# A change to a kernel

A Trainium2 kernel in raw Bass. Each change is traced through the code before it is run; then its result is given, and at the end why.

## The inputs

From the reference program:

~~~python
D_MODEL = 1024
BATCH = 1
SEQ = 1024
DEPTH = 1
D_MIX = D_MODEL
SB_HEAD_DIM = 64
D_SB = D_MIX // 2
SB_HEADS = D_SB // SB_HEAD_DIM
BLOCK_Q = 128
D_LRU = D_MIX // 4
LRU_BLOCKS = 4
LRU_BLOCK = D_LRU // LRU_BLOCKS
LRU_CONV_WIDTH = 4
LRU_C = 8.0
D_CONF = D_MIX // 4
CONF_CONV_WIDTH = 31
D_IN = 3 * D_SB + 2 * D_LRU + 2 * D_CONF
N_GROUPS = 4
EXPERTS_PER_GROUP = 8
N_EXPERTS = N_GROUPS * EXPERTS_PER_GROUP
TOP_K_FINE = 2
D_EXPERT = D_MODEL // 2
MOE_BLOCK = 256
EPS = 1e-6
DEPTH_2 = 2
GRID_W = 64
CTX_LEN = 256
DEEPNORM_ALPHA = (2 * DEPTH_2) ** 0.25
DEEPNORM_BETA = (8 * DEPTH_2) ** -0.25
LN_EPS = 1e-6
N_EVEN = (DEPTH_2 + 1) // 2
N_ODD = DEPTH_2 // 2
GLA_HEADS = 4
GLA_DK = 64
GLA_DV = 128
GLA_QK_W = GLA_HEADS * GLA_DK
GLA_V_W = GLA_HEADS * GLA_DV
GLA_GATE_RANK = 16
GLA_TAU = 16.0
GLA_CHUNK = 64
MLA_HEADS = 8
MLA_NOPE = 64
MLA_ROPE = 32
MLA_V = 64
MLA_Q_RANK = 256
MLA_KV_RANK = 128
MLA_V_W = MLA_HEADS * MLA_V
MLA_SCALE = (MLA_NOPE + MLA_ROPE) ** -0.5
def setup_inputs(seed=0):
    out = dict(first_inputs(seed))
    for name, value in second_inputs(seed + 1).items():
        if name != "x":
            out[name + "_2"] = value
    return out
def setup_inputs(seed=0):
    import zlib
    import numpy as np
    out = dict(_drawn_inputs(seed))
    spreads = {}
    factors = {'k_norm_g': 2.785,
     'lru_ba': 8.0,
     'lru_bx': 6.201,
     'conf_ln_b': 4.255,
     'conf_pw_b': 2.903,
     'ctx_2': 8.0,
     'c_ctx_2': 4.153,
     'ada_b_2': 5.148,
     'gla_b_2': 8.0,
     'gla_norm_g_2': 8.0,
     'mla_q_norm_g_2': 8.0,
     'mla_w_uq_2': 6.905,
     'mla_kv_norm_g_2': 8.0,
     'sgu_b_2': 4.841}
    for name, (base, spread) in spreads.items():
        noise = np.random.default_rng([zlib.crc32(name.encode()), seed]).standard_normal(out[name].shape)
        drawn = base * np.exp(spread * noise) if base else spread * noise
        out[name] = jnp.asarray(drawn.astype(out[name].dtype))
    for name, factor in factors.items():
        out[name] = (out[name] * factor).astype(out[name].dtype)
    return out
~~~

## The kernel

This version passes the check below. Parts that the changes do not touch are left out, as marked.

~~~python
from contextlib import ExitStack
import concourse.bass as bass
from concourse import mybir
F32 = mybir.dt.float32
F32R = mybir.dt.float32r
I32 = mybir.dt.int32
U32 = mybir.dt.uint32
ALU = mybir.AluOpType
ACT = mybir.ActivationFunctionType
AX = mybir.AxisListType.X
ADD, SUB, MUL, MAX, MIN = ALU.add, ALU.subtract, ALU.mult, ALU.max, ALU.min
EPS = 1e-6
# ... lines 13 to 16 left out
    def up(self, *key):
        self.n += self.step
        assert not Signal.settled or self.count[key] == self.n, (self.sem, key)
        self.count[key] = self.n
        return self.sem, self.step
    def at(self, *key):
        return self.sem, self.count[key] if Signal.settled else self.count.get(key, 0)
# ... lines 24 to 26 left out
    def up(self, *key):
        return self.base.up(self.stage, *key)
    def at(self, *key):
        return self.base.at(self.stage, *key)
# ... lines 31 to 42 left out
    def wait_ge(self, sem, value):
        if value > self.had.get(id(sem), 0):
            self.had[id(sem)] = value
            self.e.wait_ge(sem, value)
# ... lines 47 to 51 left out
        self.banks, self.bank, self.before, self.empty = banks, {}, {}, {}
        self.start()
    def start(self):
        self.at, self.held = {}, {}
    def take(self, key, order):
        n = self.at.get(order, 0)
        self.at[order] = n + 1
# ... lines 59 to 61 left out
        self.before[key] = self.held.get(b)
# ... lines 63 to 118 left out
def build(nc, A, out):
    constants_at = {}
    at = 0
# ... lines 122 to 128 left out
    with ctx:
        MEM = ctx.enter_context(nc.sbuf_tensor("mem", [128, 401 * K4 // 2], F32))
# ... lines 131 to 142 left out
        def mem(kb, shape, p=128):
            n = 1
            for s in shape:
                n *= s
            o = round(kb * K4)
            ap = MEM[0:p, o:o + n]
            if len(shape) == 2:
                ap = ap.rearrange("p (a b) -> p a b", a=shape[0])
            if len(shape) == 3:
                ap = ap.rearrange("p (a b c) -> p a b c", a=shape[0], b=shape[1])
            return ap
# ... lines 154 to 199 left out
        class Pieces:
# ... lines 201 to 237 left out
            def split_scalar(self, p, i):
                kb, _, R, n = self.pieces[i]
                w = R // 2 * n
                p.wait_ge(*self.landed(i))
                for q in range(2):
                    h, _ = self.halves(kb, w, q)
                    p.e.activation(h, mem(kb + 8, [R * n])[:, w * q:w * q + w], ACT.Copy).then_inc(*self.hi_done.up(i, q))
# ... lines 245 to 278 left out
        class Turned:
# ... lines 280 to 352 left out
            def split_scalar(self, p, half=None, cs=range(8)):
                for q, c, m in self.blocks(half, cs):
                    s_ = slice(128 * self.g * q, 128 * self.g * q + 128 * m)
                    src, h = PB.ps(self.name, q, c)[:, 0:128 * m], self.dst.hi[c][:, s_]
                    p.wait_ge(*self.pe.at(q, c))
                    if self.shift is None:
                        o = p.e.activation(h, src, ACT.Copy, scale=self.scale[:, c:c + 1])
                    else:
                        if c % 2 and self.mods:
                            p.wait_ge(*self.dve.at("mod", q, c))
                        else:
                            p.then(p.e.activation(src, src, ACT.Identity, scale=self.scale[:, c:c + 1], bias=self.shift[:, c:c + 1]),
                                   self.act, "mod", q, c)
                        o = p.e.activation(h, src, ACT.Copy)
                    o.then_inc(*self.act.up("hi", q, c))
# ... lines 368 to 438 left out
        def norm1_scalar(p):
# ... lines 440 to 443 left out
            WI.split_scalar(p, 0)
            p.wait_ge(*g1_in.at())
            n1.split_scalar(p, 0)
            WI.split_scalar(p, 1)
# ... lines 448 to 535 left out
        def project_scalar(p, lru, conf):
            for k, (j, half) in enumerate(CU):
                if k == 1:
                    n1.split_scalar(p, 1)
# ... lines 540 to 544 left out
                if k >= 2:
                    WI.split_scalar(p, k)
                run(conf, 6 * (k == 3))
            for j in range(4):
# ... lines 549 to 556 left out
                if j == 2:
                    WI.split_scalar(p, 4)
            p.e.preload_act_table_set(LN_EXP)
            for k, (e, half) in enumerate(QKT):
# ... lines 561 to 569 left out
                if k in SPLIT_AT:
                    WI.split_scalar(p, SPLIT_AT[k])
# ... lines 572 to 1062 left out
            rsqrt(p, NR[3 * half + t], PB.ps("on", half, t), 128 * (j1 - j0), on_act, half, t).then_inc(*on_act.up("r", half, t))
# ... lines 1064 to 1071 left out
                                             ).then_inc(*on_dve.up("y", half, j))
            for t, (j0, j1) in enumerate(GROUPS):
                for j in range(j0, j1):
                    p.wait_ge(*on_act.at("hi", half, j))
                    p.e.tensor_tensor(YL[j][:, s0], yt(j)[:, s0], YH[j][:, s0].bitcast(F32), SUB).then_inc(*on_dve.up("lo", half, j))
        def w_out_tensor(p):
            out_norm_tensor(p, 0)
            p.wait_ge(*wo_dve.at(7))
            for i in range(NT):
                p.wait_ge(*on_dve.at("lo", i // 4, 3))
                for q in range(2):
                    ps = take(p, "wo", i, q)
                    for j in range(8):
                        last = mm3(p, ps[:, :], Y2, WO2_, j, slice(128 * i, 128 * i + 128), slice(512 * q, 512 * q + 512), j == 0, j == 7)
                    last.then_inc(*wo_pe.up(i, q))
                if i == 0:
                    out_norm_tensor(p, 1)
        def w_out_scalar(p):
            out_norm_scalar(p, 0)
            for j in range(6, 8):
                split_wo_scalar(p, j)
            out_norm_scalar(p, 1)
        def w_out_vector(p):
            out_norm_vector(p, 0)
            for j in range(4, 8):
                split_wo_vector(p, j)
            for i in range(NT):
                p.wait_ge(*x_in[i].at("again"))
                for q in range(2):
                    s_ = slice(512 * q, 512 * q + 512)
                    p.wait_ge(*wo_pe.at(i, q))
                    p.e.tensor_tensor(X[:, i, s_], PB.ps("wo", i, q), X[:, i, s_], ADD).then_inc(*wo_dve.up("x", i, q))
                    PB.frees(("wo", i, q), wo_dve.at("x", i, q))
                if i == 0:
                    out_norm_vector(p, 1)
                p.wait_ge(*wo_dve.at("x", i, 1))
                bn_row(p, n2_dve, i, X[:, i, :])
# ... lines 1109 to 1115 stand in the diff
        cond_in, bias_in, ada_out = load("cond_in"), load("ada_bias_in"), load("ada_out")
        ada_pe, ada_act, ada_pool_ = sig("ada_pe"), sig("ada_act"), sig("ada_pool")
        def ada_pool(p):
            p.e.dma_start(cnd[:, 0:8], A["c_2"][0].rearrange("(p c) -> p c", c=8)).then_inc(*cond_in.up("c"))
            p.e.dma_start(cnd[:, 8:16], A["c_ctx_2"].rearrange("(p c) -> p c", c=8)).then_inc(*cond_in.up("all"))
            p.wait_ge(*on_pe.at("sum", 1, 2))
            p.e.memset(SCP, 0.0).then_inc(*ada_pool_.up("zero"))
        def ada_silu(p):
            p.wait_ge(*cond_in.at("all"))
            p.wait_ge(*ada_pool_.at("zero"))
            p.e.activation(SCP[:, :, 0:2], cnd.rearrange("p (m c) -> p c m", m=2), ACT.Silu).then_inc(*ada_act.up("silu"))
        def ada_slot(i):
            return slot_in[{184.5: 104}.get(ADA_AT[i][0], ADA_AT[i][0])]
        def ada_fetch(p, i):
            g, k = i // 4, i % 4
            if i >= 5:
                p.wait_ge(*ada_pe.at(i - 5))
            if i == 5:
                p.wait_ge(*n2_pe.at("t", 0, 7))
                p.wait_ge(*h2_out.at(3))
            for h in range(2):
                dst, n0 = mem(ADA_AT[i][h], [2048]), 2048 * g
                for l, (a, b) in enumerate(((n0, min(n0 + 2048, 3072)), (max(n0, 3072), n0 + 2048))):
                    if a < b:
                        p.e.dma_start(dst[:, a - n0:b - n0],
                                      A["ada_w_2"][l].rearrange("(p c) n -> p c n", c=8)[:, 2 * k + h, a - 3072 * l:b - 3072 * l]
                                      ).then_inc(*ada_slot(i).up("ada", i, h, l))
        def ada_landed(i):
            return ada_slot(i).at("ada", i, 1, 0 if i < 4 else 1)
        def ada_sync(p):
# ... lines 1146 to 1151 stand in the diff
            for i in range(2, 12):
                ada_fetch(p, i)
        def ada_tensor(p, i0, i1):
            for i in range(i0, i1):
                g, k = i // 4, i % 4
                ps = take_bank(p, 5 + g, "ada", g) if k == 0 else PB.ps("ada", g)
                if k == 0:
                    p.wait_ge(*ada_act.at("silu"))
                    p.wait_ge(*bias_in.at())
                    for j in range(4):
                        n = 4 * g + j
                        mm(p, ps[32 * j:32 * j + 32, :], cst("ident")[0:12, n:n + 1].broadcast_to([12, 32]), BIA, True, False)
                p.wait_ge(*ada_landed(i))
                for h in range(2):
                    for j in range(4):
                        last = mm(p, ps[32 * j:32 * j + 32, :], SCP[:, 2 * k + h, :], mem(ADA_AT[i][h], [2048])[:, 512 * j:512 * j + 512],
                                  False, k == 3 and h == 1)
                last.then_inc(*ada_pe.up(i))
        def ada_rows(p, g):
            p.wait_ge(*ada_pe.at(4 * g + 3))
            p.then(p.e.activation(ARW[g], PB.ps("ada", g), ACT.Copy), ada_act, "rows", g)
            PB.frees(("ada", g), ada_act.at("rows", g))
            for j in range(4):
                n = 4 * g + j
                p.e.dma_start(ada_d[n // 6, :, 512 * (n % 6):512 * (n % 6) + 512], ARW[g][32 * j:32 * j + 2, :]).then_inc(*ada_out.up(n))
        h2d = nc.dram_tensor("h2d", [T, D], F32).ap()
        y2d = nc.dram_tensor("y2d", [2 * T, D], F32).ap()
        H2T = mem(128, [8, T])
        WR = mem(33, [8, 36])
        G2R = mem(196, [1024])
        H2 = [mem(kb, [D]) for kb in (112, 116, 120, 124, 96, 100, 104, 108)]
        LT = mem(60, [512])
        FEW = (0, 1, 2, 3, 4)
        wr_in, g2_in, h2_out, h2_rest_out = load("wr_in"), load("g2_in"), load("h2_out"), load("h2_rest_out")
        n2_pe, n2_act, n2_dve = sig("n2_pe"), sig("n2_act"), sig("n2_dve")
        def norm2_sync(p):
# ... lines 1188 to 1194 stand in the diff
            p.e.tensor_tensor(sq8, sq8, mvv[:, :, 1], ADD).then_inc(*n2_dve.up("ms"))
            p.wait_ge(*n2_act.at("rs"))
            p.wait_ge(*g2_in.at())
            for q in range(2):
                for j in range(4):
                    i = 4 * q + j
                    if i == 6:
                        p.wait_ge(*ada_pe.at(1))
                    p.e.scalar_tensor_tensor(H2[i], X[:, i, :], rs8[:, i:i + 1], G2R, MUL, MUL).then_inc(*n2_dve.up("h", i))
                for c in range(1, 8, 2):
                    p.wait_ge(*n2_pe.at("t", q, c))
                    p.e.tensor_copy(H2T[:, c, 512 * q:512 * q + 512], PB.ps("h2", q, c)).then_inc(*n2_dve.up("t", q, c))
                    PB.frees(("h2", q, c), n2_dve.at("t", q, c))
        def norm2_scalar(p):
            ada_silu(p)
            p.e.preload_act_table_set(LN_EXP)
            p.wait_ge(*n2_dve.at("ms"))
            rsqrt(p, rs8, sq8, 1, n2_act, "rs").then_inc(*n2_act.up("rs"))
            for q in range(2):
                for j in range(4):
                    i = 4 * q + j
                    p.wait_ge(*n2_dve.at("h", i))
                    p.e.dma_start(h2d[128 * i:128 * i + 128, :], H2[i]).then_inc(*(h2_rest_out if q else h2_out).up(i))
                for c in range(0, 8, 2):
                    p.wait_ge(*n2_pe.at("t", q, c))
                    p.e.activation(H2T[:, c, 512 * q:512 * q + 512], PB.ps("h2", q, c), ACT.Copy).then_inc(*n2_act.up("t", q, c))
                    PB.frees(("h2", q, c), n2_act.at("t", q, c))
            p.wait_ge(*n2_pe.at("logits"))
            p.e.activation(LT[0:36, :], PB.ps("logits")[0:36, :], ACT.Copy)
            p.e.activation(LT[64:100, :], PB.ps("logits")[64:100, :], ACT.Copy).then_inc(*n2_act.up("logits"))
            PB.frees(("logits",), n2_act.at("logits"))
        def norm2_tensor(p):
            ada_tensor(p, 0, 2)
            for q in range(2):
                for c in range(8):
                    ps = take(p, "h2", q, c, order=FEW)
                    for j in range(4):
# ... lines 1232 to 1238 stand in the diff
                for q in range(2):
                    p.wait_ge(*(n2_dve if c % 2 else n2_act).at("t", q, c))
                    last = mm(p, ps[64 * q:64 * q + 36, :], WR[:, c, :], H2T[:, c, 512 * q:512 * q + 512], c == 0, c == 7)
            last.then_inc(*n2_pe.up("logits"))
            p.wait_ge(*n2_act.at("logits"))
            for i in range(NT):
                q0 = 64 * (i // 4)
                ps = PB.ps("tokens", i // 4) if i % 4 else take(p, "tokens", i // 4, order=FEW)
# ... lines 1247 to 1253 stand in the diff
            for s in shape:
                n *= s
            ap = mem(rt_at[0], list(shape))
            rt_at[0] += n / 256
            return ap
        rt_pe, rt_act, rt_dve = sig("rt_pe"), sig("rt_act"), sig("rt_dve")
        L = tmp(8, 36)
        LC, LF = L[:, :, 0:4], L[:, :, 4:36]
        i4 = cst("iota")[:, 0:4].unsqueeze(1).broadcast_to([128, 8, 4])
        i32_ = cst("iota")[:, 0:32].unsqueeze(1).broadcast_to([128, 8, 32])
        x4, x1, x2 = tmp(8), tmp(8), tmp(8)
        mc, ec, oc, sc, wg_ = tmp(8), tmp(8, 4), tmp(8, 4), tmp(8), tmp(8)
        mask, pen, LM = tmp(8, 32), tmp(8, 32), tmp(8, 32)
        m1, m2, o1, o2 = tmp(8), tmp(8), tmp(8, 32), tmp(8, 32)
        G1, G2 = small(8), small(8)
        e2, s2 = tmp(8), tmp(8)
        OO, PR, TOT = tmp(8, 32), tmp(8, 32), tmp(32)
        NV, NVI, CN, ON, BO = tmp(32), tmp(32), tmp(32), tmp(32), tmp(32)
        PO, OV, PS_ = tmp(8, 32), tmp(8, 32), tmp(8, 2)
        EB, EF = tmp(15, 32), tmp(16)
        EI = small(16).bitcast(I32)
        SLOT, BLK, RH, SL = tmp(16), tmp(16), mem(56, [16, NBLK]), mem(34.5, [16, 128])
        ROW, TOK = tmp(NBLK), tmp(NBLK)
        TABS = small(2 * NBLK).bitcast(I32)
        TAB, TROW = TABS[:, 0:NBLK], TABS[:, NBLK:2 * NBLK]
        def onehot(p, o, i, v, n, iota, idx, *key):
            p.then(p.e.tensor_tensor(o, i, bcast(v, n), ALU.is_equal), rt_dve, "eq", *key)
            p.then(p.e.tensor_scalar(o, o, -64.0, 64.0, MUL, ADD), rt_dve, "far", *key)
            p.then(p.e.tensor_tensor(o, o, iota, ADD), rt_dve, "at", *key)
            p.then(p.e.tensor_reduce(idx, o, AX, MIN), rt_dve, "first", *key)
            p.then(p.e.tensor_tensor(o, iota, bcast(idx, n), ALU.is_equal), rt_dve, "hot", *key)
        def whole(p, o, i, n, *key):
            p.then(p.e.tensor_scalar(o, i, 1.0 / n, -0.5 * (n - 1) / n, MUL, ADD), rt_dve, "middle", *key)
            p.then(p.e.tensor_scalar(o, o, 12582912.0, None, ADD), rt_dve, "rounded", *key)
            p.then(p.e.tensor_scalar(o, o, 12582912.0, None, SUB), rt_dve, "whole", *key)
        def router_vector(p):
# ... lines 1290 to 1339 left out
            p.then(e.tensor_tensor(OV, OV, BO.unsqueeze(1).broadcast_to([128, 8, 32]), MUL), rt_dve, "moved")
            p.then(e.tensor_tensor(PO, PO, OV, ADD), rt_dve, "slot")
            p.then(e.tensor_tensor(PO, PO, cst("eidx").unsqueeze(1).broadcast_to([128, 8, 32]), ADD), rt_dve, "place")
            for k, o in enumerate((o1, o2)):
                p.then(e.tensor_tensor(OV, PO, o, MUL), rt_dve, "of", k)
                p.then(e.tensor_reduce(PS_[:, :, k], OV, AX, ADD), rt_dve, "pos", k)
            place_ = PS_.rearrange("p a b -> p (a b)")
            whole(p, BLK, place_, 128, "block")
            e.scalar_tensor_tensor(SLOT, BLK, -128.0, place_, MUL, ADD).then_inc(*rt_dve.up("slot in block"))
            p.then(e.tensor_tensor(RH, cst("iota")[:, 0:NBLK].unsqueeze(1).broadcast_to([128, 16, NBLK]),
                                   BLK.unsqueeze(2).broadcast_to([128, 16, NBLK]), ALU.is_equal), rt_dve, "in block")
            e.tensor_tensor(RH, RH, cst("row").unsqueeze(2).broadcast_to([128, 16, NBLK]), MUL).then_inc(*rt_dve.up("row in block"))
            p.wait_ge(*rt_dve.at("slot in block"))
            for i in range(4):
                s_ = slice(4 * i, 4 * i + 4)
                e.tensor_tensor(SL[:, s_, :], cst("iota").unsqueeze(1).broadcast_to([128, 4, 128]),
                                SLOT[:, s_].unsqueeze(2).broadcast_to([128, 4, 128]), ALU.is_equal).then_inc(*rt_dve.up("in slot", i))
            io15 = cst("iota")[:, 0:15].unsqueeze(2).broadcast_to([128, 15, 32])
            p.then(e.tensor_tensor(EB, NVI.unsqueeze(1).broadcast_to([128, 15, 32]), io15, ALU.is_le), rt_dve, "eb")
            p.then(e.tensor_reduce(EF[:, 0:15], EB, AX, ADD), rt_dve, "ef")
            p.then(e.tensor_scalar(EF[:, 0:15], EF[:, 0:15], 31.0, None, MIN), rt_dve, "ef31")
            p.then(e.tensor_copy(EF[:, 15:16], NVI[:, 31:32]), rt_dve, "en")
            e.tensor_copy(EI, EF).then_inc(*rt_dve.up("ei"))
        def table_vector(p):
            p.wait_ge(*rt_pe.at("tab"))
            ps = PB.ps("tab")[:, 0:NBLK]
            p.then(p.e.tensor_scalar(ROW, ps, 0.0, 8192.0, ALU.is_equal, MUL), rt_dve, "none")
            p.then(p.e.scalar_tensor_tensor(ROW, ps, -1.0, ROW, ADD, ADD), rt_dve, "row")
            PB.frees(("tab",), rt_dve.at("row"))
            whole(p, TOK, ROW, 2, "token")
            p.e.tensor_copy(TAB, TOK).then_inc(*rt_dve.up("tab"))
            p.e.tensor_copy(TROW, ROW).then_inc(*rt_dve.up("rows"))
            for i in range(3):
                WE.split_vector(p, i)
        def router_scalar(p):
            p.wait_ge(*rt_dve.at("ec"))
# ... lines 1376 to 1382 stand in the diff
            p.wait_ge(*rt_dve.at("oo"))
            mm(p, ps[:, 0:256], cst("sltu"), OO.rearrange("p a b -> p (a b)"), True, False)
            p.wait_ge(*rt_dve.at("pr", 7))
            mm(p, ps[:, 0:256], cst("ones"), PR.rearrange("p a b -> p (a b)"), False, True).then_inc(*rt_pe.up("pos"))
            ps = take(p, "tot", order=FEW)
            p.wait_ge(*rt_dve.at("tot"))
            mm(p, ps[:, 0:32], cst("ones"), TOT, True, True).then_inc(*rt_pe.up("tot"))
        def table_tensor(p):
            ps = take(p, "tab", order=FEW)
            for i in range(16):
                p.wait_ge(*rt_dve.at("row in block"))
                p.wait_ge(*rt_dve.at("in slot", i // 4))
                last = mm(p, ps[:, 0:NBLK], SL[:, i, :], RH[:, i, :], i == 0, i == 15)
            last.then_inc(*rt_pe.up("tab"))
# ... lines 1397 to 1404 stand in the diff
        for e in range(NEXP):
            turns += [(e, UW), (e + 1, GW), (e, DW)]
        slots = [RING[i % len(RING)] for i in range(6 * NEXP)]
        slots[-3], slots[-2] = slots[-2], slots[-3]
        pieces, place = [], {}
        for e, (nm, c, n) in turns:
            if e < NEXP:
                for q in range(2):
                    r = slice(c // 2 * q, c // 2 * q + c // 2)
                    place[nm, e, q] = len(pieces)
                    pieces.append((slots[len(pieces)], [(A[nm][0, e].rearrange("(p c) n -> p c n", c=c)[:, r, :], 0, n)],
                                   c // 2, n))
        WE = Pieces("experts", pieces, slot_in)
        XGB = [mem(196, [1024]), mem(192, [1024])]
        XTB = [mem(40, [8, 128]), mem(44, [8, 128])]
        SGB = [mem(48, [512]), mem(50, [512])]
        HDB = [mem(52, [512]), mem(54, [512])]
        HTB = [mem(56, [4, 128]), mem(58, [4, 128])]
        YBE = [mem(60, [1024]), mem(184, [1024])]
        XH = [[rounded(o + 2 * q, 512) for q in range(4)] for o in (40, 176)]
        HH = [[rounded(o + 2 * q, 512) for q in range(2)] for o in (56, 188)]
        rows_in = [load("rows0_in"), load("rows1_in")]
        y_out = [load("y0_out"), load("y1_out")]
        moe_pe, moe_act, moe_dve, moe_pool = sig("moe_pe"), sig("moe_act"), sig("moe_dve"), sig("moe_pool")
        def cols(parts, n):
            return [x[:, 128 * c:128 * c + 128] for x in parts for c in range(n)]
        def experts_sync(p):
            first = {0: [n2_pe.at("t", 1, 7), h2_rest_out.at(7)], 1: [ada_pe.at(7)], 2: [ada_pe.at(8)],
                     3: [ada_pe.at(10)], 4: [n2_pe.at("logits")], 5: [n2_pe.at("logits")], 6: [ada_pe.at(9)]}
            for i in range(len(pieces)):
                WE.fetch(p, i, *first.get(i, []))
                if i == len(pieces) // 2:
                    p.wait_ge(*rt_dve.at("rows"))
                    p.wait_ge(*rt_dve.at("ei"))
                    p.wait_ge(*ada_out.at(11))
                    p.e.dma_start(CXR, A["ctx_2"][0].rearrange("(t p) d -> p t d", p=128)).then_inc(*ctx_in.up())
        def gather(p, n):
            k = n % 2
            if n >= 2:
                p.wait_ge(*moe_pe.at("x", n - 2, 1))
            p.wait_ge(*moe_pool.at(k))
            p.e.indirect_dma_start(out=XGB[k], out_offset=None, in_=h2d,
                                   in_offset=bass.IndirectOffsetOnAxis(ap=TAB[:, n:n + 1].bitcast(U32), axis=0),
                                   bounds_check=T - 1, oob_is_err=False).then_inc(*rows_in[k].up(n))
        def scatter(p, n):
            k = n % 2
            p.wait_ge(*rt_dve.at("rows"))
            p.wait_ge(*moe_act.at("y", n, 1))
            p.e.indirect_dma_start(out=y2d, out_offset=bass.IndirectOffsetOnAxis(ap=TROW[:, n:n + 1].bitcast(U32), axis=0),
                                   in_=YBE[k], in_offset=None, bounds_check=2 * T - 1, oob_is_err=False).then_inc(*y_out[k].up(n))
        def experts_pool(p):
            p.wait_ge(*rt_dve.at("tab"))
# ... lines 1457 to 1462 stand in the diff
                p.wait_ge(*moe_dve.at("hd", e - 2))
                gather(p, e)
                scatter(p, e - 2)
            scatter(p, NEXP - 2)
            p.wait_ge(*moe_pe.at("gu", NEXP - 1, 1, 1))
            moves_pool(p, (2, 3, 4, 5))
            scatter(p, NEXP - 1)
        def experts_tensor(p):
            turn_tensor(p, 0)
            product_tensor(p, 0, 0, None)
            for e in range(NEXP):
                product_tensor(p, e, 1, (lambda: turn_tensor(p, e + 1)) if e + 1 < NEXP else None)
                if e + 1 < NEXP:
                    product_tensor(p, e + 1, 0, lambda: turn_hidden_tensor(p, e))
                else:
                    turn_hidden_tensor(p, e)
                    nC.turn_tensor(p, 0, CTX_ORDER[0:4], order=TURN_BANKS)
                down_tensor(p, e)
        def turn_tensor(p, n):
            k = n % 2
            p.wait_ge(*rows_in[k].at(n))
            for q in range(2):
                ps = take_bank(p, q, "x", n, q)
                for c in range(4):
                    last = p.e.transpose(ps[:, 128 * c:128 * c + 128], XGB[k][:, 4 * q + c::8], cst("ident"))
                last.then_inc(*moe_pe.up("x", n, q))
        def product_tensor(p, n, v, middle):
            hi, lo = cols(XH[n % 2][0:2], 4), cols(XH[n % 2][2:4], 4)
            for q in range(2):
                i = place[("exp_w_gate", "exp_w_up")[v], n, q]
                if q == 0:
                    ps = take_bank(p, 2 + v, "gu", n, v)
                    p.wait_ge(*moe_dve.at("x", n, 1))
                p.wait_ge(*WE.lo_done.at(i, 1))
                x = Two(hi[4 * q:4 * q + 4], lo[4 * q:4 * q + 4])
                for c in range(4):
                    last = mm3(p, ps[:, :], x, WE.two[i], c, slice(0, 128), slice(0, 512), q + c == 0, q == 1 and c == 3)
                last.then_inc(*moe_pe.up("gu", n, v, q))
                WE.frees(i, moe_pe.at("gu", n, v, q))
                if q == 0 and middle is not None:
                    middle()
        def turn_hidden_tensor(p, n):
            ps = take_bank(p, 4, "h", n)
            p.wait_ge(*moe_dve.at("hd", n))
            for j in range(4):
                last = p.e.transpose(ps[:, 128 * j:128 * j + 128], HDB[n % 2][:, j::4], cst("ident"))
            last.then_inc(*moe_pe.up("h", n))
        def down_tensor(p, n):
            h, l = HH[n % 2]
            pss = [take_bank(p, 5 + o, "y", n, o) for o in range(2)]
            p.wait_ge(*moe_dve.at("h", n))
            for q in range(2):
                i = place["exp_w_down", n, q]
                p.wait_ge(*WE.lo_done.at(i, 1))
                x = Two(cols([h], 4)[2 * q:2 * q + 2], cols([l], 4)[2 * q:2 * q + 2])
                for o in range(2):
                    for j in range(2):
                        last = mm3(p, pss[o][:, :], x, WE.two[i], j, slice(0, 128), slice(512 * o, 512 * o + 512),
                                   q + j == 0, q == 1 and j == 1)
                    last.then_inc(*moe_pe.up("y", n, q, o))
                WE.frees(i, moe_pe.at("y", n, q, 1))
        def ahead_scalar(p, i):
            if i + 3 < len(pieces):
                WE.split_scalar(p, i + 3)
        def ahead_vector(p, i):
# ... lines 1528 to 1537 stand in the diff
                product_scalar(p, e, 1, (lambda: turn_scalar(p, e + 1)) if e + 1 < NEXP else None)
                if e + 1 < NEXP:
                    product_scalar(p, e + 1, 0, lambda: turn_hidden_scalar(p, e))
                else:
                    context_norm_scalar(p)
                    turn_hidden_scalar(p, e)
                    WV.split_scalar(p, 1)
                    nC.split_scalar(p, 0, CTX_ORDER[0:4])
                for q in range(2):
                    ahead_scalar(p, place["exp_w_down", e, q])
                    if q:
                        down_scalar(p, e)
        def turn_scalar(p, n):
            for q in range(2):
                p.wait_ge(*moe_pe.at("x", n, q))
                if n >= 2:
                    p.wait_ge(*moe_pe.at("gu", n - 2, 1, 1))
                p.e.activation(XH[n % 2][q], PB.ps("x", n, q), ACT.Copy).then_inc(*moe_act.up("x", n, q))
        def product_scalar(p, n, v, middle):
            for q in range(2):
                ahead_scalar(p, place[("exp_w_gate", "exp_w_up")[v], n, q])
                if q == 0 and middle is not None:
                    middle()
            if v == 0:
                p.wait_ge(*moe_pe.at("gu", n, 0, 1))
                if n >= 2:
                    p.wait_ge(*moe_dve.at("hd", n - 2))
                p.e.activation(SGB[n % 2], PB.ps("gu", n, 0), ACT.Silu).then_inc(*moe_act.up("silu", n))
                PB.frees(("gu", n, 0), moe_act.at("silu", n))
        def turn_hidden_scalar(p, n):
            p.wait_ge(*moe_pe.at("h", n))
            if n >= 2:
                p.wait_ge(*moe_pe.at("y", n - 2, 1, 1))
            p.e.activation(HH[n % 2][0], PB.ps("h", n), ACT.Copy).then_inc(*moe_act.up("h", n))
        def down_scalar(p, n):
            k = n % 2
            if n >= 2:
                p.wait_ge(*y_out[k].at(n - 2))
            for o in range(2):
                p.wait_ge(*moe_pe.at("y", n, 1, o))
# ... lines 1578 to 1584 stand in the diff
                if e == NEXP - 6:
                    context_stats_vector(p)
                product_vector(p, e, 1, (lambda: turn_vector(p, e + 1)) if e + 1 < NEXP else None)
                if e + 1 < NEXP:
                    product_vector(p, e + 1, 0, lambda: turn_hidden_vector(p, e))
                else:
                    turn_hidden_vector(p, e)
                for q in range(2):
                    ahead_vector(p, place["exp_w_down", e, q])
        def turn_vector(p, n):
            for q in range(2):
                l = XH[n % 2][2 + q]
                p.wait_ge(*moe_act.at("x", n, q))
                if n >= 2:
                    p.wait_ge(*moe_pe.at("gu", n - 2, 1, 1))
                p.e.tensor_tensor(l, PB.ps("x", n, q), XH[n % 2][q].bitcast(F32), SUB).then_inc(*moe_dve.up("x", n, q))
                PB.frees(("x", n, q), moe_dve.at("x", n, q))
        def product_vector(p, n, v, middle):
            for q in range(2):
                ahead_vector(p, place[("exp_w_gate", "exp_w_up")[v], n, q])
                if q == 0 and middle is not None:
                    middle()
            if v == 1:
                if n == NEXP - 1:
                    nC.center_vector(p)
                p.wait_ge(*moe_pe.at("gu", n, 1, 1))
# ... lines 1611 to 1616 stand in the diff
                    nC.norm_vector(p)
        def turn_hidden_vector(p, n):
            h, l = HH[n % 2]
            p.wait_ge(*moe_act.at("h", n))
            if n >= 2:
                p.wait_ge(*moe_pe.at("y", n - 2, 1, 1))
            p.e.tensor_tensor(l, PB.ps("h", n), h.bitcast(F32), SUB).then_inc(*moe_dve.up("h", n))
            PB.frees(("h", n), moe_dve.at("h", n))
        ov_pe, ov_act, ov_dve, ov_pool = sig("ov_pe"), sig("ov_act"), sig("ov_dve"), sig("ov_pool")
        ov_rows = [load("ov_rows0_in"), load("ov_rows1_in")]
        ov_w = [load("ov_gate_in"), load("ov_up_in"), load("ov_down_in")]
        ov_y = [load("ov_y0_out"), load("ov_y1_out")]
        OVW = [mem(72, [8, 512]), mem(126, [8, 512]), mem(88, [4, 1024])]
        XGO = [mem(188, [1024]), mem(142, [1024])]
        def overflow(p, name, body):
            p.wait_ge(*rt_dve.at("ei"))
            blocks = p.e.value_load(EI[0:1, 15:16], min_val=0, max_val=15)
            p.wait_ge(*moe_pe.at("y", NEXP - 1, 1, 1))
            p.wait_ge(*moe_act.at("y", NEXP - 1, 1))
            for k in range(2):
                p.wait_ge(*y_out[k].at(NEXP - 2 + k))
            had = dict(p.had)
            with p.e.If(blocks > 0):
                body(p)
                p.wait_ge(*ov_pe.at("y", NOV - 1, 1))
                for k in range(2):
                    p.wait_ge(*ov_y[k].at(NOV - 1 - (NOV - 1 - k) % 2))
                p.e.nop()
            p.had = had
        def overflow_sync(p):
            for b in range(NOV):
                if b:
                    p.wait_ge(*ov_pe.at("y", b - 1, 1))
                expert = p.e.value_load(EI[0:1, b:b + 1], min_val=0, max_val=31)
                for v, (nm, c, n) in enumerate((GW, UW, DW)):
                    p.e.dma_start(OVW[v], A[nm][0, bass.ds(expert, 1)].rearrange("a (p c) n -> p (a c) n", c=c)
                                  if not isinstance(p.e, Still) else None).then_inc(*ov_w[v].up(b))
# ... lines 1654 to 1753 left out
        def moves_pool(p, tiles_):
            for i in tiles_:
                p.e.tensor_copy(XC[i], X[:, i, :]).then_inc(*moe_pool.up("moved", i))
        def combine_vector(p, i):
            for q in range(2):
                if q:
                    p.wait_ge(*cb_dve.at(2 * i))
                elif i >= 2:
                    p.wait_ge(*moe_pool.at("moved", i))
# ... lines 1763 to 1790 left out
        def mods_pool(p):
# ... lines 1792 to 1796 left out
            p.wait_ge(*ada_out.at(11))
# ... lines 1798 to 1828 left out
        def context_scalar(p):
            nC.split_scalar(p, 0, CTX_ORDER[4:8])
            WV.split_scalar(p, 0)
            for i in range(2):
                values_out(p, i)
        def even_norms_vector(p):
            for k in range(4):
# ... lines 1836 to 1841 left out
                p.wait_ge(*moe_pool.at("moved", 7))
            nL.split_vector(p, 3)
        def even_norms_scalar(p):
            p.e.preload_act_table_set(LN_EXP)
            for k in range(4):
                nL.stats_scalar(p, k)
                nL.norm_scalar(p, k)
                nL.split_scalar(p, k, range(4))
# ... lines 1850 to 1852 left out
                nL.split_scalar(p, k, range(4, 8))
# ... lines 1854 to 2000 left out
        def even_scalar(p, norms):
            even_elementwise(p, "scalar", WV.split_scalar, norms, gla_ahead_scalar(p))
# ... lines 2003 to 2801 left out
        class Post:
# ... lines 2803 to 2819 left out
            def rows_sync(self, p):
                l = self.layer
                p.wait_ge(*ada_out.at(11))
# ... lines 2823 to 2839 left out
            def split_scalar(self, p):
                self.before(p)
                for j in range(8):
                    if j not in self.made[0]:
                        self.hi_y(p, j)
                for j in range(8):
                    if j not in self.made[1]:
                        self.hi_w(p, j)
# ... lines 2848 to 3045 left out
        def odd_scalar(p):
            nO.split_scalar(p, 0, range(1, 2))
            WD.split_scalar(p, 0)
            nO.split_scalar(p, 0, range(2, 4))
            nO.stats_scalar(p, 1)
            WD.split_scalar(p, 1)
            nO.norm_scalar(p, 1)
            nO.split_scalar(p, 0, range(4, 8))
            nO.split_scalar(p, 1, range(4))
            for i in range(8):
                if i == 4:
                    nO.split_scalar(p, 1, range(4, 8))
# ... lines 3058 to 3060 left out
                if i == 5:
                    WD.split_scalar(p, 2)
# ... lines 3063 to 3065 left out
            for n, (name, j0) in enumerate(CHANNELS):
# ... lines 3067 to 3069 left out
                for j, half in JH:
# ... lines 3071 to 3079 left out
                    if (j, half) == (0, 1):
                        WD.split_scalar(p, 3 + n)
                    if n == 7 and (j, half) == (1, 0):
                        WD.split_scalar(p, 11)
# ... lines 3084 to 3102 left out
        def beside_post0_scalar(p):
            def beside(i):
                if i == 5:
                    nO.stats_scalar(p, 0)
                elif i == 6:
                    nO.norm_scalar(p, 0)
                    nO.split_scalar(p, 0, range(1))
# ... lines 3110 to 3243 left out
        od = out[0].rearrange("(t p) d -> p t d", p=128)
        out_done = load("out_done")
        def out_sync(p):
            for i in range(NT):
                for s_ in post1.columns(i):
                    p.wait_ge(*post1.done(i, s_))
                    p.e.dma_start(od[:, i, s_], post1.x(i)[:, s_]).then_inc(*out_done.up(i, s_.start))
            p.wait_ge(*out_done.at(7, 512))
            kept(p)
            p.wait_ge(*h2_out.at(3))
            p.wait_ge(*h2_rest_out.at(7))
            p.wait_ge(*ada_out.at(11))
            for k in range(2):
                p.wait_ge(*y_out[k].at(NEXP - 2 + k))
        def sync(e):
            p = On(e)
            prologue_sync(p)
            project_sync(p)
            attention_sync(p)
            ada_sync(p)
            experts_sync(p)
            even_ahead_sync(p)
            overflow(p, "sync", overflow_sync)
            even_sync(p)
            gla_sync(p)
            up_sync(p)
            latent_done(p)
            post0.rows_sync(p)
            odd_sync(p)
            out_sync(p)
        def tensor(e):
            p = On(e)
            p.wait_ge(*consts_in.at())
            conf = conf_tensor(p)
            project_tensor(p, lru_tensor(p), conf)
            attention_tensor(p, conf)
# ... lines 3280 to 3287 stand in the diff
            even_tensor(p, latents_tensor(p))
            gla_tensor(p)
            up_tensor(p)
            latent_tensor(p)
            post0.tensor3(p)
            odd_tensor(p)
            post1.tensor3(p, ((4, 5, 6, 7, 0, 1, 2), (3,)))
        def scalar(e):
            p = On(e)
            norm1_scalar(p)
            conf = conf_scalar(p)
            project_scalar(p, lru_scalar(p), conf)
            attention_scalar(p, conf)
            w_out_scalar(p)
            norm2_scalar(p)
            router_scalar(p)
            experts_scalar(p)
            context_scalar(p)
            overflow(p, "scalar", overflow_scalar)
            even_norms_scalar(p)
            even_scalar(p, latents_scalar(p))
            gla_scalar(p)
            up_scalar(p)
            latent_scalar(p)
            post0.split_scalar(p)
            post0.scalar(p, beside_post0_scalar(p))
            odd_scalar(p)
            post1.scalar(p)
        def vector(e):
            p = On(e)
            norm1_vector(p)
            conf = conf_vector(p)
            project_vector(p, lru_vector(p), conf)
            attention_vector(p, conf)
            w_out_vector(p)
            norm2_vector(p)
# ... lines 3324 to 3380 left out
~~~

## The check

Each version is built for the chip and then run in the instruction-level simulator with its race detector on. The run must end, and the outputs must be finite and agree with the reference within bounds. A version can fail by a data race, a semaphore race, a deadlock, NaN or inf, wrong values, a read of memory that it has not written, or a refusal by the build. The simulator fills memory that was never written with NaN and refuses most reads of bytes that still belong to an earlier tile.

## Change 1, to the kernel above

~~~diff
--- before.py
+++ after.py
@@ -1109,7 +1109,7 @@
         ada_d = nc.dram_tensor("ada_d", [2, 2, 3072], F32).ap()
         cnd = small(16)
         SCP = mem(192.5, [8, 32])
-        BIA = mem(62, [512], p=12)
+        BIA = mem(194, [512], p=12)
         ARW = [mem(kb, [512]) for kb in (32, 51.5, 53.5)]
         ADA_AT = [(144, 152), (184.5, 104), (64, 72), (80, 88), (160, 168), (112, 120), (184.5, 176), (64, 72), (80, 88), (160, 168), (112, 120),
                   (184.5, 176)]
@@ -1146,6 +1146,7 @@
             p.wait_ge(*on_dve.at("y", 1, 3))
             ada_fetch(p, 0)
             p.wait_ge(*on_pe.at("sum", 1, 2))
+            p.e.dma_start(BIA, A["ada_b_2"].rearrange("l (h n) -> (l h) n", n=512)).then_inc(*bias_in.up())
             ada_fetch(p, 1)
             p.e.dma_start(G2R, A["norm2_g"].broadcast_to([128, 1024])).then_inc(*g2_in.up())
             norm2_sync(p)
@@ -1188,7 +1189,6 @@
             p.wait_ge(*wo_pe.at(7, 1))
             p.e.dma_start(WR[:, :, 0:4], A["router_coarse"][0].rearrange("(p c) g -> p c g", c=8)).then_inc(*wr_in.up("c"))
             p.e.dma_start(WR[:, :, 4:36], A["router_fine"][0].rearrange("(p c) g -> p c g", c=8)).then_inc(*wr_in.up("all"))
-            p.e.dma_start(BIA, A["ada_b_2"].rearrange("l (h n) -> (l h) n", n=512)).then_inc(*bias_in.up())
         def norm2_vector(p):
             p.wait_ge(*n2_dve.at("mv", 7))
             p.then(p.e.tensor_tensor(sq8, mvv[:, :, 0], mvv[:, :, 0], MUL), n2_dve, "sq")
@@ -1232,7 +1232,8 @@
                         p.wait_ge(*n2_dve.at("h", 4 * q + j))
                         last = p.e.transpose(ps[:, 128 * j:128 * j + 128], H2[4 * q + j][:, c::8], cst("ident"))
                     last.then_inc(*n2_pe.up("t", q, c))
-                ada_tensor(p, 2 + q, 3 + q)
+                if q == 0:
+                    ada_tensor(p, 2, 3)
             ps = take(p, "logits", order=FEW)
             p.wait_ge(*wr_in.at("all"))
             for c in range(8):
@@ -1247,7 +1248,7 @@
                 last = p.e.transpose(ps[:, 36 * (i % 4):36 * (i % 4) + 36], LT[q0:q0 + 36, 128 * (i % 4):128 * (i % 4) + 128],
                                      cst("ident")[q0:q0 + 36, q0:q0 + 36])
             last.then_inc(*n2_pe.up("tokens"))
-            ada_tensor(p, 4, 9)
+            ada_tensor(p, 3, 7)
         rt_at = [34.5]
         def tmp(*shape):
             n = 1
@@ -1376,7 +1377,7 @@
             p.e.activation(ec, ec, ACT.Exp).then_inc(*rt_act.up("ec"))
             p.wait_ge(*rt_dve.at("d2"))
             p.e.activation(e2, e2, ACT.Exp).then_inc(*rt_act.up("e2"))
-            for g in range(3):
+            for g in range(2):
                 ada_rows(p, g)
         def router_tensor(p):
             ps = take(p, "pos", order=FEW)
@@ -1397,8 +1398,6 @@
         def rows_pool(p):
             p.wait_ge(*n2_dve.at("h", 7))
             p.e.memset(XGB[0], 0.0).then_inc(*moe_pool.up(0))
-            p.wait_ge(*ada_pe.at(11))
-            p.e.memset(XGB[1], 0.0).then_inc(*moe_pool.up(1))
         RING = [96, 64, 80, 112, 128, 144, 160]
         GW, UW, DW = ("exp_w_gate", 8, 512), ("exp_w_up", 8, 512), ("exp_w_down", 4, 1024)
         turns = [(0, GW)]
@@ -1457,6 +1456,8 @@
             p.wait_ge(*h2_out.at(3))
             p.wait_ge(*h2_rest_out.at(7))
             gather(p, 0)
+            p.wait_ge(*ada_pe.at(11))
+            p.e.memset(XGB[1], 0.0).then_inc(*moe_pool.up(1))
             gather(p, 1)
             mods_pool(p)
             for e in range(2, NEXP):
@@ -1528,10 +1529,12 @@
             if i + 3 < len(pieces):
                 WE.split_vector(p, i + 3)
         def experts_scalar(p):
-            for i in range(3):
+            for i in range(2):
                 WE.split_scalar(p, i)
+            ada_rows(p, 2)
+            WE.split_scalar(p, 2)
             p.wait_ge(*rt_dve.at("tab"))
-            p.wait_ge(*ada_out.at(11))
+            p.wait_ge(*ada_out.at(7))
             turn_scalar(p, 0)
             product_scalar(p, 0, 0, None)
             for e in range(NEXP):
@@ -1578,7 +1581,7 @@
                 p.e.activation(YBE[k][:, 512 * o:512 * o + 512], PB.ps("y", n, o), ACT.Copy).then_inc(*moe_act.up("y", n, o))
                 PB.frees(("y", n, o), moe_act.at("y", n, o))
         def experts_vector(p):
-            p.wait_ge(*ada_out.at(11))
+            p.wait_ge(*ada_out.at(7))
             turn_vector(p, 0)
             product_vector(p, 0, 0, None)
             for e in range(NEXP):
@@ -1611,6 +1614,8 @@
                 p.wait_ge(*moe_act.at("silu", n))
                 if n >= 2:
                     p.wait_ge(*moe_pe.at("h", n - 2))
+                else:
+                    p.wait_ge(*ada_out.at(11))
                 p.e.tensor_tensor(HDB[n % 2], PB.ps("gu", n, 1), SGB[n % 2], MUL).then_inc(*moe_dve.up("hd", n))
                 PB.frees(("gu", n, 1), moe_dve.at("hd", n))
                 if n == NEXP - 1:
@@ -3280,8 +3285,9 @@
             w_out_tensor(p)
             norm2_tensor(p)
             router_tensor(p)
+            ada_tensor(p, 7, 9)
+            table_tensor(p)
             ada_tensor(p, 9, 12)
-            table_tensor(p)
             experts_tensor(p)
             context_tensor(p)
             overflow(p, "tensor", overflow_tensor)
~~~

### Trace

1. The hunks in diff order:
 - `BIA` moves from kb 62 to kb 194 (12 partitions, 2 KiB each).
 - Its DMA (`bias_in`) moves from the end of `norm2_sync` to `ada_sync`, between fetches 0 and 1.
 - `norm2_tensor`: ada tile 3 leaves the loop. After "tokens", `ada_tensor(p, 3, 7)` replaces `(4, 9)`.
 - `router_scalar`: `ada_rows` runs only for g = 0, 1.
 - `rows_pool`: the wait on `ada_pe.at(11)` and the memset of `XGB[1]` move into `experts_pool`, after `gather(p, 0)`.
 - `experts_scalar`: splits 0 and 1, then `ada_rows(p, 2)`, then split 2. The wait becomes `ada_out.at(7)`.
 - `experts_vector`: its opening wait becomes `ada_out.at(7)`.
 - `product_vector`: for n < 2, a wait on `ada_out.at(11)` before the write of `HDB`.
 - Tensor order: router, ada 7 to 8, table, ada 9 to 11, experts.

2. New place of `BIA`. One kb is 1 KiB per partition, so it spans 194 to 196. `SCP = mem(192.5, [8, 32])` ends at 193.5, `G2R` starts at 196, and ada tile 1 at 184.5 ends at 192.5. None of them meets it. `XGB[1]` is 192 to 196 and covers both `SCP` and `BIA`; its memset waits `ada_pe.at(11)`. The last read of `BIA` is at i = 8, k = 0, and matmuls complete in order, so 11 covers it. The earlier owner of 194 to 196 is in lines left out. The DMA follows `on_pe.at("sum", 1, 2)`, the same wait that precedes the printed writes of `SCP` and `G2R` on either side. No conflict is shown.

3. Who orders the bias data before its read? `p.wait_ge(*bias_in.at())` precedes the four bias matmuls, and `bias_in` has one increment of 16. The DMA no longer waits on `wo_pe.at(7, 1)`, but it also no longer writes kb 62. Closed.

4. Can the new tensor order deadlock with the fetches? Fetch i ≥ 5 waits `ada_pe.at(i - 5)`:
 - Fetch 5 waits for 0, `n2_pe.at("t", 0, 7)` and `h2_out.at(3)`, all ahead of tensor tile 5.
 - Fetch 7 waits for tile 2, fetch 8 for tile 3. Tile 3 now comes after "tokens", and tile 8 after the router.
 - Fetch 11 waits for tile 6, issued before `router_tensor`.

 Each fetch waits only on a tile earlier than the one that consumes it. Reuse of 64, 80, 160, 112 and 184.5 keeps its five-tile distance. No cycle.

5. PSUM banks. `take_bank(p, 5 + g, "ada", g)` takes banks 5, 6, 7 at i = 0, 4, 8. The groups named by `order=FEW` stay in 0 to 4, so "tokens", "pos", "tot" and "tab" cannot clear the written-bits of an open ada group. Group 0 stays open across "logits" and "tokens" in its own bank. Bank 5 is retaken by "y" only after `PB.frees(("ada", 0), ...)`, and bank 6 likewise for group 1. Bank 7 is freed in the later `ada_rows(p, 2)`, and that release travels with its key. Closed.

6. Scalar against tensor. `ada_rows(p, 1)` waits for `ada_pe` 7, which follows `router_tensor`. That needs `rt_dve` "oo", "pr" and "tot"; both Exp results the router takes from the scalar engine precede the rows. `WE.split_scalar(p, 1)` waits for piece 1, whose fetch waits for `ada_pe.at(7)`. `ada_rows(p, 2)` waits for tile 11, after `table_tensor`, which needs only vector results made before `table_vector`. The vector splits come after "rows". No cycle here.

7. Pool. `experts_pool` waits for "tab", gathers block 0, waits for `ada_pe` 11, fills `XGB[1]`, then gathers block 1. `gather` keeps `moe_pool.at(k)`, and `up(0)` still precedes `up(1)`. Tile 11 needs nothing from Pool after gather 0. Closed.

8. Bytes read by the row DMAs. `ARW` spans 32 to 34, 51.5 to 53.5 and 53.5 to 55.5. `SGB[1]` (50 to 52) meets `ARW[1]`. `HDB[0]` (52 to 54) meets `ARW[1]` and `ARW[2]`, and `HDB[1]` (54 to 56) meets `ARW[2]`. `SGB` writes are meant to be guarded by `ada_out.at(7)`, and the first `HDB` writes by `ada_out.at(11)`. The intended coverage is right, provided the value for 7 means that DMAs 0 to 7 are finished.

9. Does it mean that? `ada_out = load("ada_out")` is one semaphore. `ada_rows` increments it with `.then_inc(*ada_out.up(n))` for n = 0 to 11. `up` adds one step each time, and a DMA's step is 16, so `at(7)` is 8 × 16 = 128 and `at(11)` is 192. The scalar queue issues n = 4 to 7 in `ada_rows(p, 1)`, then two weight splits, then n = 8 to 11 in `ada_rows(p, 2)`. Is there a wait on `ada_out` between n = 7 and n = 8? `ada_rows` waits only on `ada_pe` and, through `p.then`, on `ada_act`; the splits wait on pieces. None waits on `ada_out`.

10. All four later DMAs are issued before the scalar engine reaches `p.wait_ge(*ada_out.at(7))`. Suppose DMAs 0 to 6 have given 112 and DMA 7 only part of its 16. Increments from DMA 8 can then bring the value to 128 while DMA 7 still reads `ARW[1]`. The Trainium skill's page on DMA says completion is not FIFO per issuing engine, and that two DMAs in flight on one semaphore let a partial threshold pass early. Issue from one scalar queue is therefore no defence.

11. The vector engine has the same wait at the top of `experts_vector`. Nothing orders it before the scalar issues n = 8 to 11, nor makes those DMAs wait for it. The threshold 128 can thus be met by different increments on two engines. The previous version waited only for `ada_out.at(11)`, the full 192, which no subset can reach. The printed `h2_out` and `h2_rest_out` are also waited at their totals, and `rows_in` and `y_out` are split by parity.

12. Would a memory race come first? `SGB[1]` is written at block 1, well after the opening wait, so the semaphore fault is met earlier. The `HDB` guard uses 192 and is sound. The late waits in `mods_pool`, `experts_sync` and `out_sync` also use 192.

13. Weighing. Placement, banks, fetch order and liveness close. The fault is `ada_out.at(7)`: a mid-count threshold on a semaphore whose last four DMA increments are not ordered after DMA 7's completion or after the waits. This lack of ordering is structural, independent of timing, although the values may come out right. The forecast is that the race detector reports a semaphore race on `ada_out` at the scalar or vector wait for 128. The remaining doubt is whether the detector treats DMAs of one queue as completing in order.

Verdict before the run: it fails with a semaphore race (chance of passing: 13 in 100).

### Result

The version failed with a semaphore race.

~~~text
SemaphoreRace: Activation (I-12763) waits for semaphore $153 ada_out >= 128, which can be met by Activation (I-12734) (incremented it to 16), Activation (I-12735) (incremented it to 32), Activation (I-12736) (incremented it to 48), Activation (I-12737) (incremented it to 64), Activation (I-12741) (incremented it to 80), Activation (I-12742) (incremented it to 96), Activation (I-12743) (incremented it to 112), Activation (I-12744) (incremented it to 128) and also by Activation (I-12741) (incremented it to 80), Activation (I-12742) (incremented it to 96), Activation (I-12743) (incremented it to 112), Activation (I-12744) (incremented it to 128), Activation (I-12754) (incremented it to 144), Activation (I-12755) (incremented it to 160), Activation (I-12756) (incremented it to 176), Activation (I-12757) (incremented it to 192): on hardware the wait may pass after either.
~~~

## Trying a fix

Steps 9 and 10 found it: the message's second set lacks I-12734 to I-12737 and counts I-12754 to I-12757 from `ada_rows(p, 2)`. The scalar wait for 128 must precede those four, which also protects the vector wait; 192 elsewhere remains valid.

~~~diff
--- before.py
+++ after.py
@@ -1532,8 +1532,8 @@
             for i in range(2):
                 WE.split_scalar(p, i)
+            p.wait_ge(*ada_out.at(7))
             ada_rows(p, 2)
             WE.split_scalar(p, 2)
             p.wait_ge(*rt_dve.at("tab"))
-            p.wait_ge(*ada_out.at(7))
             turn_scalar(p, 0)
             product_scalar(p, 0, 0, None)
~~~

DMAs 8 to 11 are now issued only after all increments of DMAs 0 to 7 have arrived, so they are ordered after the increments that either wait for 128 counts. The scalar write of `SGB` still follows that wait. DMAs 4 to 7 need nothing later from the scalar engine, so no cycle arises, and every count stays. The remaining risk is a hidden fault, such as the unseen earlier owner of kb 194. Chance of passing: 84 in 100.

The patched version passed the check.

The run confirms that both waits for 128 are now free of the race and that no other checked fault shows; the patched version was not run on a chip. The patch cures the fault and keeps all of the change's other moves. It gives up the overlap of DMAs 8 to 11 with DMAs 0 to 7, and holds the `ARW[2]` copy and `WE.split_scalar(p, 2)` behind the wait too.

## Why change 1 failed

For a wait for at least a count, an increment that it did not count is safe when ordered after the wait, or after the increments that it counted. The simulator's race detector applies this, and the last four row DMAs were ordered after neither. Before the change the same waits took the total, which needs every increment.

On a chip the wait could pass early, but likely harmlessly (not run). `SGB[1]` (50 to 52) overlaps `ARW[1]` (51.5 to 53.5). Before writing it, the scalar engine runs `turn_hidden_scalar(p, 0)`, which needs "h" 0, hence "hd" 0, which the vector engine writes after its wait for 192. No printed expert buffer written before that wait for 192 overlaps `ARW`.

The trace in hindsight. The forecast was right, by the real cause; steps 9 and 10 decided it. The result answers the doubt left in step 13 for this wait: the detector does not take the increments of `ada_out` by DMAs of one queue as arriving in order. The message names the scalar wait; step 11's vector wait has the same form but is not named, and the patched version keeps it, now sound. Step 12 did not look for the ordering through "hd" 0 that protects `SGB[1]`, so it left the harm unweighed. The earlier owner of 194 to 196 in step 2 rested on left-out lines; the patched version keeps that placement and passes.

To carry over. When a wait on a semaphore shared by several DMAs takes less than the total, check whether later DMAs on that semaphore can be issued before the counted ones have finished. If so, issue them after a wait for the counted ones, wait for the total, or use a separate semaphore.
